# A change to a kernel

A Trainium2 kernel in Tile for eight cores. Each change is traced through the code before it is run; then its result is given, and at the end why.

## The inputs

From the reference program:

~~~python
D_MODEL = 1024
BATCH = 1
SEQ = 1024
DEPTH = 1
CHUNK = 64
N_PREV_CHUNKS = 8
BAND_CHUNKS = N_PREV_CHUNKS + 1
N_HEADS = 16
HEAD_DIM = 64
D_ATTN = N_HEADS * HEAD_DIM
D_CONV = D_MODEL
CONV_WIDTH = 3
MAX_REL = 256
D_FF = 4 * D_MODEL
N_BRANCHES = 2
EPS = 1e-6
NEG_INF = -1e30
kernel_name = "chunk_causal_hybrid_attn_shortconv_block"
_drawn_inputs = setup_float32
def setup_float32(seed: int = 0) -> dict:
    key = jax.random.key(0)
    ks = jax.random.split(key, 20)
    f32 = jnp.float32
    d_in = 3 * D_ATTN + 3 * D_CONV
    return {
        "x": jax.random.normal(ks[0], (BATCH, SEQ, D_MODEL), f32),
        "norm1_g": 1.0 + 0.05 * jax.random.normal(ks[1], (D_MODEL,), f32),
        "w_in": jax.random.normal(ks[2], (D_MODEL, d_in), f32) * D_MODEL ** -0.5,
        "q_norm_g": 1.0 + 0.05 * jax.random.normal(ks[3], (HEAD_DIM,), f32),
        "k_norm_g": 1.0 + 0.05 * jax.random.normal(ks[4], (HEAD_DIM,), f32),
        "rel_bias": 0.5 * jax.random.normal(ks[5], (N_HEADS, 2 * MAX_REL + 1), f32),
        "conv_w": jax.random.normal(ks[6], (CONV_WIDTH, D_CONV), f32) * CONV_WIDTH ** -0.5,
        "conv_b": 0.02 * jax.random.normal(ks[7], (D_CONV,), f32),
        "w_attn_proj": jax.random.normal(ks[8], (D_ATTN, D_MODEL), f32) * D_ATTN ** -0.5,
        "w_conv_proj": jax.random.normal(ks[9], (D_CONV, D_MODEL), f32) * D_CONV ** -0.5,
        "w_gate": jax.random.normal(ks[10], (D_MODEL, N_BRANCHES * D_MODEL), f32) * D_MODEL ** -0.5,
        "b_gate": 0.02 * jax.random.normal(ks[11], (N_BRANCHES * D_MODEL,), f32),
        "w_out": jax.random.normal(ks[12], (D_MODEL, D_MODEL), f32) * D_MODEL ** -0.5,
        "norm2_g": 1.0 + 0.05 * jax.random.normal(ks[13], (D_MODEL,), f32),
        "w_up": jax.random.normal(ks[14], (D_MODEL, D_FF), f32) * D_MODEL ** -0.5,
        "w_down": jax.random.normal(ks[15], (D_FF, D_MODEL), f32) * D_FF ** -0.5,
    }
def setup_float32(seed=0):
    import zlib
    import numpy as np
    out = dict(_drawn_inputs(seed))
    spreads = {}
    factors = {'q_norm_g': 8.0, 'k_norm_g': 8.0, 'conv_b': 5.523, 'b_gate': 8.0}
    for name, (base, spread) in spreads.items():
        noise = np.random.default_rng([zlib.crc32(name.encode()), seed]).standard_normal(out[name].shape)
        drawn = base * np.exp(spread * noise) if base else spread * noise
        out[name] = __import__('jax').numpy.asarray(drawn.astype(out[name].dtype))
    for name, factor in factors.items():
        out[name] = (out[name] * factor).astype(out[name].dtype)
    return out
def setup_inputs():
    return {k: jnp.asarray(v).astype(jnp.bfloat16) for k, v in setup_float32(0).items()}
~~~

## The kernel

This version passes the check below.

~~~python
import concourse.bass as bass
from concourse import mybir
from concourse.masks import make_identity
from concourse.kernels.custom_comms.mesh import (
    tile_mesh_allgather_device,
    tile_mesh_alltoall_device,
)
AF = mybir.ActivationFunctionType
ALU = mybir.AluOpType
BF = mybir.dt.bfloat16
F32 = mybir.dt.float32
GROUPS = [list(range(8))]
EPS = 1e-6
NEG = -1e30
def input_shard_spec():
    every = ("core_a", "core_b", "hbm")
    return {
        "rel_bias": (every, None),
        "conv_w": (None, every),
        "conv_b": (every,),
        "w_gate": (None, every),
        "b_gate": (every,),
    }
def kernel(tc, ins, outs):
    nc = tc.nc
    x, w_in = ins["x"][0], ins["w_in"]
    out = outs[0][0]
    with (
        tc.sbuf_pool(name="const", bufs=1) as cp,
        tc.sbuf_pool(name="work", bufs=2) as wp,
        tc.sbuf_pool(name="weights", bufs=14) as wc,
        tc.psum_pool(name="ps", bufs=2) as ps,
    ):
        def dep(inst, prev, kind, reason):
            tc.add_manual_dep(inst.ins, prev.ins.name,
                              mybir.DependencyInfo(kind, mybir.DependencyReason.DATA), reason=reason)
        bulk = []
        def load(dst, src, behind=None):
            d = nc.sync.dma_start(out=dst, in_=src)
            if behind:
                dep(d, behind, mybir.DependencyClass.Sync, "leave the queue to the exchange")
            depth = 6 if len(bulk) < 18 else 3
            if len(bulk) >= depth:
                dep(d, bulk[-depth], mybir.DependencyClass.Sync, "load pacing")
            bulk.append(d)
        def slot(name):
            return wc.tile([128, 4096], BF, name=name, tag="wch")
        pid = nc.sync.partition_id()
        ppid = nc.gpsimd.partition_id()
        xts = []
        xall = wp.tile([128, 8192], BF, name="xall", tag="xall", bufs=1)
        win_t = [slot("wqkv"), slot("wconv")]
        win = [t[:, 0:3072].rearrange("p (k j c) -> p k j c", k=8, j=3) for t in win_t]
        def load_x(i):
            t = xall[:, i * 1024:(i + 1) * 1024]
            load(t, x[i * 128:(i + 1) * 128, :])
            xts.append(t)
        def load_win(j, a, b):
            load(win[j // 3][:, a:b, j % 3, :],
                 w_in[a * 128:b * 128, bass.ds(pid * 128 + j * 1024, 128)].rearrange("(k p) c -> p k c", p=128))
        load_x(0)
        load_x(1)
        load_win(0, 0, 4)
        load_win(1, 0, 4)
        load_x(2)
        load_win(0, 4, 8)
        load_win(1, 4, 8)
        load_x(3)
        load_win(2, 0, 8)
        for i in range(4, 8):
            load_x(i)
        for j in (4, 5, 3):
            load_win(j, 0, 8)
        wg = [t[:, 3072:4096].rearrange("p (k c) -> p k c", k=4) for t in win_t]
        for a in range(2):
            load(wg[a], ins["w_gate"][a * 512:(a + 1) * 512, :].rearrange("(k p) c -> p k c", p=128))
        x_own = cp.tile([128, 1024], BF, name="x_own")
        def chunk(src, behind=None):
            t = slot("wch")
            p, a, b = src.shape
            v = t[:].rearrange("p (a b) -> p a b", a=a)
            load(v[:, 0:a // 2], src[:, 0:a // 2], behind)
            load(v[:, a // 2:a], src[:, a // 2:a])
            return v
        wz = cp.tile([128, 128], BF, name="wz")
        nc.vector.memset(wz[:], 0.0)
        warm = cp.tile([128, 1], F32, name="warm")
        nc.scalar.activation(warm[:], wz[:, 0:1], AF.Exp)
        prm = cp.tile([22, 128], BF, name="prm")
        nc.scalar.dma_start(out=prm[0:8, :], in_=ins["norm1_g"][:].rearrange("(k p) -> k p", p=128))
        wacc = ps.tile([128, 512], F32, name="wacc", tag="acc")
        for _ in range(36):
            nc.tensor.matmul(wacc[:, 0:128], lhsT=wz[:], rhs=wz[:], start=True, stop=True)
        half = cp.tile([128, 4], F32, name="half")
        nc.vector.memset(half[:], -0.5)
        qn = [cp.tile([128, 3, 128], BF, name=f"qn{b}") for b in range(2)]
        sqs = [cp.tile([128, 4, 65], F32, name=f"sqs{b}") for b in range(2)]
        for b in range(2):
            nc.vector.memset(qn[b][:, 0:2, :], 0.0)
            nc.vector.memset(sqs[b][:, :, 64:65], EPS)
        U = cp.tile([128, 1026], BF, name="U")
        nc.vector.memset(U[:, 0:2], 0.0)
        rbs = cp.tile([2, 512], BF, name="rbs")
        nc.gpsimd.dma_start(out=rbs[:, 0:384], in_=ins["rel_bias"][:, 129:513])
        ident = cp.tile([128, 128], BF, name="ident")
        make_identity(nc, ident[:])
        qkb = cp.tile([128, 2, 64], BF, name="qkb")
        nc.gpsimd.dma_start(out=qkb[:, 0, :], in_=ins["q_norm_g"][:].unsqueeze(0).to_broadcast([128, 64]))
        nc.gpsimd.dma_start(out=qkb[:, 1, :], in_=ins["k_norm_g"][:].unsqueeze(0).to_broadcast([128, 64]))
        nc.vector.tensor_copy(out=rbs[:, 384:512], in_=rbs[:, 383:384].to_broadcast([2, 128]))
        brev = wp.tile([128, 640], F32, name="brev", tag="t", bufs=3)[:].bitcast(BF)
        brev = brev[:, 0:768].rearrange("p (h j) -> p h j", h=2)
        def load_brev():
            for h in range(2):
                r = rbs[h:h + 1, :]
                nc.gpsimd.dma_start(out=brev[:, h, :],
                                    in_=bass.AP(r.tensor, r.offset, [list(r.ap[0]), [1, 128], [1, 384]]))
        prmT = cp.tile([128, 22], F32, name="prmT")
        g1, g2, bgt, cw, cb = prmT[:, 0:8], prmT[:, 8:16], prmT[:, 16:18], prmT[:, 18:21], prmT[:, 21:22]
        hbg = cp.tile([128, 2], F32, name="hbg")
        prm_src = [(8, 16, ins["norm2_g"][:].rearrange("(k p) -> k p", p=128)),
                   (16, 18, ins["b_gate"][:].rearrange("(k p) -> k p", p=128)),
                   (18, 21, ins["conv_w"][:, :]), (21, 22, ins["conv_b"][:].unsqueeze(0))]
        def load_prm():
            a, b, src = prm_src.pop(0)
            nc.gpsimd.dma_start(out=prm[a:b, :], in_=src)
        def prm_T(a, b):
            ptp = ps.tile([128, 1024], BF, name="ptp", tag="att")
            nc.tensor.transpose(ptp[:, 0:b], prm[0:b, :], ident[0:b, 0:b])
            nc.vector.tensor_copy(out=prmT[:, a:b], in_=ptp[:, a:b])
            if b > 16:
                nc.vector.tensor_scalar(out=hbg[:], in0=bgt, scalar1=0.5, scalar2=None, op0=ALU.mult)
        snd_c = cp.tile([128, 8, 128], BF, name="snd_c")
        snd_a = cp.tile([128, 8, 128], BF, name="snd_a")
        hT = wp.tile([128, 8, 1024], BF, name="hT", tag="hT", bufs=1)
        dgs, pss = {}, {}
        def norm1(i):
            ss = wp.tile([128, 2], F32, name="ss", tag="ss", bufs=5)
            nc.scalar.activation(snd_a[:].rearrange("p a b -> p (a b)"), xts[i], AF.Square, scale=1.0 / 32, accum_out=ss[:, 0:1])
            nc.gpsimd.tensor_scalar(out=ss[:, 1:2], in0=ss[:, 0:1], scalar1=EPS, scalar2=None, op0=ALU.add)
            nc.gpsimd.tensor_tensor(out=ss[:, 1:2], in0=ss[:, 1:2], in1=half[:, 0:1], op=ALU.pow)
            dgs[i] = ss
        def diag(i):
            dg = wp.tile([128, 128], BF, name="dg", tag="dg", bufs=2)
            nc.vector.tensor_scalar(out=dg[:], in0=ident[:], scalar1=dgs[i][:, 1:2], scalar2=None, op0=ALU.mult)
            dgs[i] = dg
        def make_hT_mm(i):
            tp = ps.tile([128, 8, 128], F32, name="htp", tag="sc")
            for k in range(8):
                nc.tensor.matmul(tp[:, k, :], lhsT=xts[i][:, k * 128:(k + 1) * 128], rhs=dgs[i][:], start=True, stop=True)
            pss["h", i] = tp
        def make_hT_out(i):
            tp = pss["h", i]
            nc.vector.tensor_tensor(out=hT[:, :, i * 128:(i + 1) * 128], in0=tp[:],
                                    in1=g1.unsqueeze(2).to_broadcast([128, 8, 128]), op=ALU.mult)
        QKT = cp.tile([128, 3, 1024], BF, name="QKT")
        V = cp.tile([128, 8, 128], BF, name="V")
        gqk = cp.tile([128, 64], F32, name="gqk")
        VA = 3
        def qkv_mm(i):
            acc = ps.tile([128, 512], F32, name="qkv", tag="acc")
            n = 256 if i < VA else 384
            for k in range(8):
                nc.tensor.matmul(acc[:, 0:n], lhsT=hT[:, k, i * 128:(i + 1) * 128],
                                 rhs=win[0][:, k].rearrange("p j c -> p (j c)")[:, 0:n], start=(k == 0), stop=(k == 7))
            pss[i] = acc
        def v_first():
            acc = ps.tile([128, 1024], BF, name="vacc", tag="att")[:].bitcast(F32)
            for i in range(VA):
                for k in range(8):
                    nc.tensor.matmul(acc[:, i * 128:(i + 1) * 128], lhsT=hT[:, k, i * 128:(i + 1) * 128],
                                     rhs=win[0][:, k, 2, :], start=(k == 0), stop=(k == 7))
            nc.scalar.copy(V[:, 0:VA, :], acc[:, 0:VA * 128].rearrange("p (a b) -> p a b", a=VA))
        rqs = {}
        def qkv_sq(i):
            acc, sq = pss[i], sqs[i % 2]
            nc.scalar.activation(sq[:, :, 0:64], acc[:, 0:256].rearrange("p (a b) -> p a b", a=4), AF.Square, scale=0.125)
            if i >= VA:
                nc.scalar.copy(V[:, i, :], acc[:, 256:384])
            rq = wp.tile([128, 4], F32, name="rq", tag="rq", bufs=3)
            rqs[i] = rq
        def qkv_sum(i):
            rq, sq = rqs[i], sqs[i % 2]
            nc.vector.tensor_reduce(out=rq[:], in_=sq[:], axis=mybir.AxisListType.X, op=ALU.add)
            nc.gpsimd.tensor_tensor(out=rq[:], in0=rq[:], in1=half[:], op=ALU.pow)
        def qk_norm(i):
            acc, q, rq = pss[i], qn[i % 2], rqs[i]
            for h in range(2):
                nc.vector.scalar_tensor_tensor(out=q[:, h, h * 64:(h + 1) * 64], in0=acc[:, h * 64:(h + 1) * 64],
                                               scalar=rq[:, h:h + 1], in1=gqk[:], op0=ALU.mult, op1=ALU.mult)
            nc.vector.tensor_tensor(out=q[:, 2, :].rearrange("p (h d) -> p h d", h=2),
                                    in0=acc[:, 128:256].rearrange("p (h d) -> p h d", h=2),
                                    in1=rq[:, 2:4].unsqueeze(2).to_broadcast([128, 2, 64]), op=ALU.mult)
        def qk_T(i):
            tp = ps.tile([128, 1024], BF, name="qkt", tag="att")
            for j in range(3):
                nc.tensor.transpose(tp[:, j * 128:(j + 1) * 128], qn[i % 2][:, j, :], ident[:])
            nc.scalar.copy(QKT[:, :, i * 128:(i + 1) * 128], tp[:, 0:384].rearrange("p (j t) -> p j t", j=3))
        bias = cp.tile([128, 2, 640], BF, name="bias")
        def make_bias():
            nc.gpsimd.tensor_copy(out=bias[:, :, 256:640], in_=brev[:, :, ::-1])
            nc.gpsimd.tensor_copy(out=bias[:, :, 0:256], in_=brev[:, :, 383:384].to_broadcast([128, 2, 256]))
            nc.gpsimd.memset(bias[0:64, :, 576:640], NEG)
            nc.gpsimd.memset(bias[64:128, :, 0:64], NEG)
        rcv_c = cp.tile([128, 8, 128], BF, name="rcv_c")
        rcv_a = cp.tile([128, 8, 128], BF, name="rcv_a")
        snd_g = cp.tile([128, 8, 256], BF, name="snd_g")
        rcv_g = cp.tile([128, 16, 128], BF, name="rcv_g")
        cst = {}
        def proj_T(w, j, th, early, mid=None):
            if early:
                acc = ps.tile([128, 1024], F32, name="cacc", tag="sc")[:, 0:512]
            else:
                acc = ps.tile([128, 512], F32, name="cacc", tag="acc")[:]
            for k in range(8):
                nc.tensor.matmul(acc, lhsT=w[k // 4][:, k % 4, j * 128:(j + 1) * 128], rhs=hT[:, k, th * 512:(th + 1) * 512],
                                 start=(k == 0), stop=(k == 7))
                if k == 3:
                    yield
                    if mid:
                        mid()
                    yield
            yield
            cst["acc"] = acc
        wcn = [win_t[1][:, a * 1536:(a + 1) * 1536].rearrange("p (k c) -> p k c", k=4) for a in range(2)]
        def conv_cg(th, early=False):
            yield from proj_T(wcn, 1, th, early)
            cgs = wp.tile([128, 512], F32, name="cgs", tag="f512", bufs=3)
            nc.scalar.copy(cgs[:], cst["acc"])
            cst["cg"] = cgs
        def conv_xc(th, early=False):
            yield from proj_T(wcn, 2, th, early)
            o = th * 512
            nc.vector.tensor_tensor(out=U[:, 2 + o:2 + o + 512], in0=cst["acc"], in1=cst["cg"][:], op=ALU.mult)
            t1 = wp.tile([128, 512], F32, name="t1", tag="f512", bufs=3)
            nc.gpsimd.tensor_scalar(out=t1[:], in0=U[:, o + 2:o + 514], scalar1=cw[:, 2:3], scalar2=cb,
                                    op0=ALU.mult, op1=ALU.add)
            cst["t1"] = t1
        def conv_bg(th, early=False):
            o = th * 512
            def taps():
                t1 = cst["t1"]
                nc.vector.scalar_tensor_tensor(out=t1[:], in0=U[:, o + 1:o + 513], scalar=cw[:, 1:2], in1=t1[:],
                                               op0=ALU.mult, op1=ALU.add)
                nc.vector.scalar_tensor_tensor(out=t1[:], in0=U[:, o:o + 512], scalar=cw[:, 0:1], in1=t1[:],
                                               op0=ALU.mult, op1=ALU.add)
            yield from proj_T(wcn, 0, th, early, taps)
            nc.vector.tensor_tensor(out=snd_c[:, th * 4:th * 4 + 4, :].rearrange("p a b -> p (a b)"),
                                    in0=cst["acc"], in1=cst["t1"][:], op=ALU.mult)
            if th == 1:
                tile_mesh_alltoall_device(tc, rcv_c[:], snd_c[:], "R p S f -> S p R f", replica_groups=GROUPS, stream="c")
        def gate(j, th):
            yield from proj_T(wg, j, th, False)
            tg = wp.tile([128, 512], F32, name="tg", tag="f512", bufs=3)
            nc.scalar.activation(tg[:], cst["acc"], AF.Tanh, bias=hbg[:, j:j + 1], scale=0.5)
            nc.gpsimd.tensor_scalar(out=snd_g[:, th * 4:th * 4 + 4, j * 128:(j + 1) * 128],
                                    in0=tg[:].rearrange("p (a b) -> p a b", a=4), scalar1=0.5, scalar2=0.5,
                                    op0=ALU.mult, op1=ALU.add)
            if j == 1 and th == 1:
                tile_mesh_alltoall_device(tc, rcv_g[:].rearrange("p (r j) f -> p r (j f)", r=8), snd_g[:],
                                          "R p S f -> S p R f", replica_groups=GROUPS, stream="g")
        def drain(g):
            for _ in g:
                pass
        def step(g):
            if g is not None:
                next(g, None)
        def span(qb):
            nk = min(qb + 1, 5)
            return nk, nk * 128
        def score_mm(qb):
            nk, W = span(qb)
            k0 = (qb + 1 - nk) * 128
            scs = []
            for h in range(2):
                sc = ps.tile([128, 1024], F32, name="sc", tag="sc")
                for a in range(0, W, 512):
                    n = min(512, W - a)
                    nc.tensor.matmul(sc[:, a:a + n], lhsT=QKT[:, h, qb * 128:(qb + 1) * 128],
                                     rhs=QKT[:, 2, k0 + a:k0 + a + n], start=True, stop=True)
                scs.append(sc)
            return dict(qb=qb, sc=scs, t=[], nm=[], P=[], rs=wp.tile([128, 2], F32, name="rsum", tag="rsum", bufs=3))
        def score_max(st, h):
            nk, W = span(st["qb"])
            t = wp.tile([128, 640], F32, name="t", tag="t", bufs=3)
            nm = wp.tile([128, 1], F32, name="nm", tag="nm", bufs=4)
            nc.vector.tensor_tensor_reduce(out=t[:, 0:W], in0=st["sc"][h][:, 0:W], in1=bias[:, h, 640 - W:640],
                                           scale=-1.0, scalar=3e38, op0=ALU.add, op1=ALU.min, accum_out=nm[:])
            st["t"].append(t)
            st["nm"].append(nm)
        def score_exp(st, h):
            nk, W = span(st["qb"])
            P = wp.tile([128, 640], BF, name="P", tag="P", bufs=4)
            nc.scalar.activation(P[:, 0:W], st["t"][h][:, 0:W], AF.Exp, bias=st["nm"][h][:], scale=-1.0,
                                 accum_out=st["rs"][:, h:h + 1])
            st["P"].append(P)
        def out_T(st):
            qb = st["qb"]
            tp = ps.tile([128, 512], F32, name="ot", tag="acc")[:].bitcast(BF)
            nc.tensor.transpose(tp[:, 0:128], st["ob"][:].rearrange("p h d -> p (h d)"), ident[:])
            nc.scalar.copy(snd_a[:, qb, :], tp[:, 0:128])
        def attend(pst, st, nst, fill, whole):
            qb = st["qb"]
            nk, W = span(qb)
            if nst:
                score_max(nst, 0)
            if pst:
                out_T(pst)
            at, PTs = [], []
            for h in range(2):
                at.append(ps.tile([128, 1024], BF, name="att", tag="att"))
                for j in range(nk):
                    nc.tensor.transpose(at[h][:, j * 128:(j + 1) * 128], st["P"][h][:, j * 128:(j + 1) * 128], ident[:])
                PTs.append(wp.tile([128, 640], BF, name="PT", tag="PT"))
            nc.vector.tensor_copy(out=PTs[0][:, 0:W], in_=at[0][:, 0:W])
            nc.scalar.copy(PTs[1][:, 0:W], at[1][:, 0:W])
            if nst:
                score_max(nst, 1)
                score_exp(nst, 0)
                score_exp(nst, 1)
            step(fill)
            if whole:
                step(fill)
                step(fill)
            o = at[0][:, 768:1024].bitcast(F32)
            for h in range(2):
                for j in range(nk):
                    nc.tensor.matmul(o[:, h * 64:(h + 1) * 64], lhsT=PTs[h][:, j * 128:(j + 1) * 128],
                                     rhs=V[:, qb + 1 - nk + j, h * 64:(h + 1) * 64],
                                     start=(j == 0), stop=(j == nk - 1))
            rr = wp.tile([128, 2], F32, name="rr", tag="rr")
            nc.vector.reciprocal(rr[:], st["rs"][:])
            st["ob"] = ob = wp.tile([128, 2, 64], BF, name="ob", tag="ob")
            nc.vector.tensor_tensor(out=ob[:], in0=o.rearrange("p (h d) -> p h d", h=2),
                                    in1=rr[:].unsqueeze(2).to_broadcast([128, 2, 64]), op=ALU.mult)
            step(fill)
        wcv = []
        first_mm = []
        def proj_own(w, rcv, a, tag):
            acc = ps.tile([128, 512 if tag == "acc" else 1024], F32, name="pacc", tag=tag)
            acc = acc[:, 0:512].rearrange("p (a b) -> p a b", a=4)
            for j in range(4):
                for k in range(8):
                    mm = nc.tensor.matmul(acc[:, j, :], lhsT=w[k // 4][:, k % 4, (a * 4 + j) * 128:(a * 4 + j + 1) * 128],
                                     rhs=rcv[:, k, :], start=(k == 0), stop=(k == 7))
                    if rcv is rcv_a and not first_mm:
                        first_mm.append(mm)
                yield
            cst["acc"] = acc
        bg1, g00, g10 = conv_bg(1), gate(0, 0), gate(1, 0)
        fills = [conv_cg(1), conv_xc(1), bg1, bg1, g00, g00, g10, g10]
        early = [conv_cg(0, True), conv_xc(0, True), conv_bg(0, True)]
        with tc.manual_schedule():
            norm1(0)
            norm1(1)
            load_brev()
            diag(0)
            prm_T(0, 8)
            st = pst = None
            for s in range(11):
                if s < 8:
                    make_hT_mm(s)
                if 3 <= s:
                    qk_T(s - 3)
                if s + 2 < 8:
                    norm1(s + 2)
                if s in (1, 2, 3):
                    make_hT_out(s)
                if s + 1 < 8:
                    diag(s + 1)
                if s < 8 and s not in (1, 2, 3):
                    make_hT_out(s)
                if s == 1:
                    nc.vector.scalar_tensor_tensor(out=gqk[:], in0=qkb[:, 0, :], scalar=0.125, in1=qkb[:, 1, :],
                                                   op0=ALU.mult, op1=ALU.mult)
                if 2 <= s < 10:
                    qk_norm(s - 2)
                if 1 <= s < 9:
                    qkv_mm(s - 1)
                    if s == VA:
                        v_first()
                    qkv_sq(s - 1)
                    qkv_sum(s - 1)
                if 4 <= s < 10:
                    step(early[(s - 4) // 2])
                    step(early[(s - 4) // 2])
                if 1 <= s < 5:
                    load_prm()
                if s == 5:
                    make_bias()
                if s == 6:
                    prm_T(8, 22)
                if s == 8:
                    st = score_mm(0)
                    for h in range(2):
                        score_max(st, h)
                        score_exp(st, h)
                if s >= 9:
                    nst = score_mm(s - 8)
                    attend(pst, st, nst, fills[s - 9], True)
                    pst, st = st, nst
            nc.gpsimd.tensor_copy(out=x_own[:], in_=xall[:, bass.ds(ppid * 1024, 1024)])
        def rows(w, n):
            r = 1024 // n
            return [chunk(ins[w][k * r:(k + 1) * r, :].rearrange("(k p) c -> p k c", p=128)) for k in range(n)]
        wcv.extend(rows("w_conv_proj", 2))
        wat = rows("w_attn_proj", 2)
        wou = rows("w_out", 2)
        late = wp.tile([128, 8192], BF, name="late", tag="xall", bufs=1)
        def part(a, n):
            return late[:, a * 128:(a + n) * 128].rearrange("p (a b) -> p a b", a=n)
        uT, mc, mT, x2T = part(0, 32), part(32, 8), part(40, 8), part(48, 8)
        x2 = late[:, 7168:8192]
        ENG = mybir.EngineType
        with tc.manual_schedule(engines={ENG.PE, ENG.Activation, ENG.DVE}):
            for qb in range(2, 8):
                nst = score_mm(qb + 1) if qb < 7 else None
                attend(pst, st, nst, fills[qb], False)
                pst, st = st, nst
            out_T(pst)
        tile_mesh_alltoall_device(tc, rcv_a[:], snd_a[:], "R p S f -> S p R f", replica_groups=GROUPS, stream="a")
        with tc.manual_schedule(engines={ENG.PE}):
            for g in (gate(0, 1), gate(1, 1)):
                drain(g)
            ycs = []
            for a in range(2):
                drain(proj_own(wcv, rcv_c, a, "acc"))
                ycs.append(cst["acc"])
            ya = None
            for a in range(2):
                drain(proj_own(wat, rcv_a, a, "sc"))
                s = slice(a * 4, a * 4 + 4)
                nc.vector.tensor_tensor(out=mc[:, s, :], in0=ycs[a], in1=rcv_g[:, 8 + a * 4:12 + a * 4, :], op=ALU.mult)
                m1 = wp.tile([128, 4, 128], BF, name="m1", tag="m1")
                nc.vector.tensor_tensor(out=m1[:], in0=cst["acc"], in1=rcv_g[:, s, :], op=ALU.mult)
                nc.vector.tensor_tensor(out=mT[:, s, :], in0=m1[:], in1=mc[:, s, :], op=ALU.add)
        wu = [chunk(ins["w_up"][:, c * 512:(c + 1) * 512].rearrange("(k p) f -> p k f", p=128)) for c in range(8)]
        ss2 = cp.tile([128, 4], F32, name="ss2")
        xo = ps.tile([128, 2, 512], F32, name="xo", tag="sc")
        def out_mm(n, ks):
            for k in ks:
                nc.tensor.matmul(xo[:, n, :], lhsT=mT[:, k, :], rhs=wou[k // 4][:, k % 4, n * 512:(n + 1) * 512],
                                 start=(k == 0), stop=(k == 7))
        def up_mm(acc, c, ks):
            for f in range(4):
                for k in ks:
                    nc.tensor.matmul(acc[:, f * 128:(f + 1) * 128], lhsT=wu[c][:, k, f * 128:(f + 1) * 128],
                                     rhs=x2T[:, k, :], start=(k == 0 and f == 0), stop=(k == 7 and f == 3))
        def x2_add(n):
            cs = slice(n * 512, (n + 1) * 512)
            nc.vector.tensor_tensor(out=x2[:, cs], in0=xo[:, n, :], in1=x_own[:, cs], op=ALU.add)
        def x2_T(n):
            tp = ps.tile([128, 1024], BF, name="x2t", tag="att")
            for k in range(4):
                nc.tensor.transpose(tp[:, k * 128:(k + 1) * 128], x2[:, (n * 4 + k) * 128:(n * 4 + k + 1) * 128], ident[:])
            ks = slice(n * 4, n * 4 + 4)
            nc.vector.tensor_tensor(out=x2T[:, ks, :], in0=tp[:, 0:512].rearrange("p (a b) -> p a b", a=4),
                                    in1=g2[:, ks].unsqueeze(2).to_broadcast([128, 4, 128]), op=ALU.mult)
        uaccs = [ps.tile([128, 512], F32, name="uacc", tag="acc") for _ in range(2)]
        with tc.manual_schedule(engines={ENG.PE, ENG.DVE}):
            out_mm(0, range(8))
            x2_add(0)
            out_mm(1, range(4))
            x2_T(0)
            out_mm(1, range(4, 8))
            x2_add(1)
            up_mm(uaccs[0], 0, range(4))
            x2_T(1)
            up_mm(uaccs[1], 1, range(4))
            up_mm(uaccs[0], 0, range(4, 8))
            up_mm(uaccs[1], 1, range(4, 8))
        for n in range(2):
            nc.scalar.activation(snd_c[:, n * 4:n * 4 + 4, :].rearrange("p a b -> p (a b)"), x2[:, n * 512:(n + 1) * 512], AF.Square, accum_out=ss2[:, n:n + 1])
        r2 = cp.tile([128, 1], F32, name="r2")
        nc.vector.tensor_tensor(out=ss2[:, 2:3], in0=ss2[:, 0:1], in1=ss2[:, 1:2], op=ALU.add)
        nc.vector.tensor_scalar(out=ss2[:, 3:4], in0=ss2[:, 2:3], scalar1=1.0 / 1024, scalar2=EPS,
                                op0=ALU.mult, op1=ALU.add)
        nc.vector.reciprocal(r2[:], ss2[:, 3:4])
        for c in range(8):
            if c < 2:
                acc = uaccs[c]
            else:
                acc = ps.tile([128, 512], F32, name="uacc", tag="acc")
                up_mm(acc, c, range(8))
            r = wp.tile([128, 512], F32, name="r", tag="f512", bufs=3)
            nc.scalar.activation(r[:], acc[:], AF.Relu)
            nc.vector.tensor_tensor(out=uT[:, c * 4:c * 4 + 4, :].rearrange("p a b -> p (a b)"), in0=r[:], in1=r[:],
                                    op=ALU.mult)
        wds = [[chunk(ins["w_down"][c * 2048:(c + 1) * 2048, b * 256:(b + 1) * 256].rearrange("(k p) f -> p k f", p=128),
                      first_mm[0] if b == 0 and c == 0 else None) for c in range(2)] for b in range(4)]
        full_t = wp.tile([128, 8192], BF, name="full", tag="hT", bufs=1)
        pieces = ((0, 256), (256, 256), (512, 256), (768, 128), (896, 128))
        fulls = [full_t[:, 8 * c0:8 * (c0 + w)].rearrange("p (r f) -> p r f", r=8) for c0, w in pieces]
        with tc.collective(replica_groups=GROUPS, shared_outs=fulls, sems=len(pieces)) as cc:
            for (c0, w), full, sem in zip(pieces, fulls, cc.sems):
                cs = slice(c0, c0 + w)
                acc = ps.tile([128, 512], F32, name="dacc", tag="acc")
                for kk in range(32):
                    nc.tensor.matmul(acc[:, 0:w], lhsT=uT[:, kk, :],
                                     rhs=wds[c0 // 256][kk // 16][:, kk % 16, c0 % 256:c0 % 256 + w],
                                     start=(kk == 0), stop=(kk == 31))
                ob = wp.tile([128, 256], BF, name="obuf", tag="obuf", bufs=5)
                nc.vector.scalar_tensor_tensor(out=ob[:, 0:w], in0=acc[:, 0:w], scalar=r2[:], in1=x2[:, cs],
                                               op0=ALU.mult, op1=ALU.add)
                inc = cc.remote_dma_broadcast_einops(full, ob[:, 0:w], remote_sem=sem, repeat="R p f -> S p R f")
                cc.wait_inc(sem, inc, acquire=[full])
                nc.scalar.dma_start(out=out[:, cs].rearrange("(r p) f -> p r f", p=128), in_=full)
~~~

## The check

Each version is built for the chip and then run in the instruction-level simulator with its race detector on. The run must end, and the outputs must be finite and agree with the reference within bounds. A version can fail by a data race, a semaphore race, a deadlock, NaN or inf, wrong values, a read of memory that it has not written, or a refusal by the build. The simulator fills memory that was never written with NaN and refuses most reads of bytes that still belong to an earlier tile. Tile gives a tile its slot at its first write; tiles of one tag take their slots in the order in which the code first writes them, while other ready work may be reordered; a deadlock over slots is found when the kernel is built.

## Change 1, to the kernel above

~~~diff
--- before.py
+++ after.py
@@ -71,9 +71,9 @@
             load_x(i)
         for j in (4, 5, 3):
             load_win(j, 0, 8)
-        wg = [t[:, 3072:4096].rearrange("p (k c) -> p k c", k=4) for t in win_t]
-        for a in range(2):
-            load(wg[a], ins["w_gate"][a * 512:(a + 1) * 512, :].rearrange("(k p) c -> p k c", p=128))
+        wg_t = cp.tile([128, 2, 4, 256], BF, name="wg")
+        wg = [wg_t[:, a] for a in range(2)]
+        load(wg_t[:].rearrange("p a k c -> p (a k) c"), ins["w_gate"][:, :].rearrange("(k p) c -> p k c", p=128))
         x_own = cp.tile([128, 1024], BF, name="x_own")
         def chunk(src, behind=None):
             t = slot("wch")
@@ -204,8 +204,6 @@
             nc.gpsimd.memset(bias[64:128, :, 0:64], NEG)
         rcv_c = cp.tile([128, 8, 128], BF, name="rcv_c")
         rcv_a = cp.tile([128, 8, 128], BF, name="rcv_a")
-        snd_g = cp.tile([128, 8, 256], BF, name="snd_g")
-        rcv_g = cp.tile([128, 16, 128], BF, name="rcv_g")
         cst = {}
         def proj_T(w, j, th, early, mid=None):
             if early:
@@ -253,11 +251,12 @@
             yield from proj_T(wg, j, th, False)
             tg = wp.tile([128, 512], F32, name="tg", tag="f512", bufs=3)
             nc.scalar.activation(tg[:], cst["acc"], AF.Tanh, bias=hbg[:, j:j + 1], scale=0.5)
-            nc.gpsimd.tensor_scalar(out=snd_g[:, th * 4:th * 4 + 4, j * 128:(j + 1) * 128],
+            nc.gpsimd.tensor_scalar(out=part(0, 16).rearrange("p (s j) f -> p s (j f)", j=2)[:, th * 4:th * 4 + 4, j * 128:(j + 1) * 128],
                                     in0=tg[:].rearrange("p (a b) -> p a b", a=4), scalar1=0.5, scalar2=0.5,
                                     op0=ALU.mult, op1=ALU.add)
             if j == 1 and th == 1:
-                tile_mesh_alltoall_device(tc, rcv_g[:].rearrange("p (r j) f -> p r (j f)", r=8), snd_g[:],
+                tile_mesh_alltoall_device(tc, part(16, 16).rearrange("p (r j) f -> p r (j f)", r=8),
+                                          part(0, 16).rearrange("p (s j) f -> p s (j f)", s=8),
                                           "R p S f -> S p R f", replica_groups=GROUPS, stream="g")
         def drain(g):
             for _ in g:
@@ -349,7 +348,8 @@
             cst["acc"] = acc
         bg1, g00, g10 = conv_bg(1), gate(0, 0), gate(1, 0)
         fills = [conv_cg(1), conv_xc(1), bg1, bg1, g00, g00, g10, g10]
-        early = [conv_cg(0, True), conv_xc(0, True), conv_bg(0, True)]
+        cg0, xc0, bg0 = conv_cg(0, True), conv_xc(0, True), conv_bg(0, True)
+        early_at = {4: (cg0,), 5: (cg0, xc0), 6: (xc0, bg0), 7: (bg0,)}
         with tc.manual_schedule():
             norm1(0)
             norm1(1)
@@ -362,10 +362,12 @@
                     make_hT_mm(s)
                 if 3 <= s:
                     qk_T(s - 3)
-                if s + 2 < 8:
+                if s + 2 < 8 and s not in (1, 2):
                     norm1(s + 2)
                 if s in (1, 2, 3):
                     make_hT_out(s)
+                if s == 2:
+                    qkv_sum(0)
                 if s + 1 < 8:
                     diag(s + 1)
                 if s < 8 and s not in (1, 2, 3):
@@ -380,16 +382,19 @@
                     if s == VA:
                         v_first()
                     qkv_sq(s - 1)
-                    qkv_sum(s - 1)
-                if 4 <= s < 10:
-                    step(early[(s - 4) // 2])
-                    step(early[(s - 4) // 2])
+                    if s in (1, 2):
+                        norm1(s + 2)
+                    if s > 1:
+                        qkv_sum(s - 1)
+                if s == 6:
+                    prm_T(8, 22)
+                for e in early_at.get(s, ()):
+                    step(e)
+                    step(e)
                 if 1 <= s < 5:
                     load_prm()
                 if s == 5:
                     make_bias()
-                if s == 6:
-                    prm_T(8, 22)
                 if s == 8:
                     st = score_mm(0)
                     for h in range(2):
@@ -409,6 +414,7 @@
         late = wp.tile([128, 8192], BF, name="late", tag="xall", bufs=1)
         def part(a, n):
             return late[:, a * 128:(a + n) * 128].rearrange("p (a b) -> p a b", a=n)
+        rcv_g = part(16, 16)
         uT, mc, mT, x2T = part(0, 32), part(32, 8), part(40, 8), part(48, 8)
         x2 = late[:, 7168:8192]
         ENG = mybir.EngineType
@@ -417,16 +423,15 @@
                 nst = score_mm(qb + 1) if qb < 7 else None
                 attend(pst, st, nst, fills[qb], False)
                 pst, st = st, nst
+            drain(gate(0, 1))
             out_T(pst)
         tile_mesh_alltoall_device(tc, rcv_a[:], snd_a[:], "R p S f -> S p R f", replica_groups=GROUPS, stream="a")
         with tc.manual_schedule(engines={ENG.PE}):
-            for g in (gate(0, 1), gate(1, 1)):
-                drain(g)
+            drain(gate(1, 1))
             ycs = []
             for a in range(2):
                 drain(proj_own(wcv, rcv_c, a, "acc"))
                 ycs.append(cst["acc"])
-            ya = None
             for a in range(2):
                 drain(proj_own(wat, rcv_a, a, "sc"))
                 s = slice(a * 4, a * 4 + 4)
@@ -436,10 +441,10 @@
                 nc.vector.tensor_tensor(out=mT[:, s, :], in0=m1[:], in1=mc[:, s, :], op=ALU.add)
         wu = [chunk(ins["w_up"][:, c * 512:(c + 1) * 512].rearrange("(k p) f -> p k f", p=128)) for c in range(8)]
         ss2 = cp.tile([128, 4], F32, name="ss2")
-        xo = ps.tile([128, 2, 512], F32, name="xo", tag="sc")
+        xo = [ps.tile([128, 1024], F32, name="xo", tag="sc") for _ in range(2)]
         def out_mm(n, ks):
             for k in ks:
-                nc.tensor.matmul(xo[:, n, :], lhsT=mT[:, k, :], rhs=wou[k // 4][:, k % 4, n * 512:(n + 1) * 512],
+                nc.tensor.matmul(xo[n][:, 0:512], lhsT=mT[:, k, :], rhs=wou[k // 4][:, k % 4, n * 512:(n + 1) * 512],
                                  start=(k == 0), stop=(k == 7))
         def up_mm(acc, c, ks):
             for f in range(4):
@@ -448,7 +453,7 @@
                                      rhs=x2T[:, k, :], start=(k == 0 and f == 0), stop=(k == 7 and f == 3))
         def x2_add(n):
             cs = slice(n * 512, (n + 1) * 512)
-            nc.vector.tensor_tensor(out=x2[:, cs], in0=xo[:, n, :], in1=x_own[:, cs], op=ALU.add)
+            nc.vector.tensor_tensor(out=x2[:, cs], in0=xo[n][:, 0:512], in1=x_own[:, cs], op=ALU.add)
         def x2_T(n):
             tp = ps.tile([128, 1024], BF, name="x2t", tag="att")
             for k in range(4):
~~~

### Trace

1. The diff in order.
   - `wg` leaves columns 3072:4096 of the two `wch` slots for a new const tile `wg_t` [128, 2, 4, 256], filled by one load.
   - `snd_g` and `rcv_g` leave the const pool. The gate output goes to `part(0,16)` and the exchange lands in `part(16,16)`, both inside `late` (tag `xall`, bufs=1).
   - The early conv generators move from s=4..9 to s=4..7.
   - `norm1(3)` and `norm1(4)` move behind `qkv_sq`, and `qkv_sum(0)` moves to s=2.
   - `prm_T(8, 22)` goes before the early steps of s=6.
   - `gate(0, 1)` is drained before the last `out_T`.
   - `xo` becomes two tiles of tag `sc`.

2. Gate weights. The shard of `w_gate` is [1024, 256]. The load writes `(a k)` = 8 blocks of 256, block a*4+k', and `proj_T` reads `w[k // 4][:, k % 4, ...]`, so k=5 reads wg_t[:,1,1], which is block 5 and rows 640:768. Both sides are [128, 8, 256] bf16. Const grows by 4096 bytes per partition and loses 4096 + 4096, so space shrinks. `win_t` keeps only columns 0:3072: `win` and `wcn` cover 2*1536 = 3072, so nothing else used the removed part.

3. Does one load fewer, or an earlier release of `win_t`, upset the weight slots? There are 14 slots: 2 win, 6 for the three `rows`, 8 for wu. So wu[6] and wu[7] wait for the win slots. Those now end with the qkv/V matmuls and `conv_bg(1)` instead of the last gate. That wait becomes weaker, and the pacing index `bulk[-depth]` only points backwards. No cycle arises.

4. norm1 order. s=0 makes norm1(2). s=1 makes diag(2), qkv_sq(0), norm1(3). s=2 makes diag(3), qkv_sq(1), norm1(4). s=3 makes norm1(5), diag(4). Every `dgs[i]` is a statistics tile before its diag. On ACT, norm1(3) now stands behind qkv_sq(0), which needs qkv_mm(0), which needs hT block 0 from s=0. None of these needs norm1(3). Tag `ss` has five slots and at most three are live.

5. qkv_sum(0) comes at s=2, before `qk_norm(0)` at the same s, so `rqs[0]` is filled. `sqs[0]` is next written by qkv_sq(2) at s=3, after that sum. `if s > 1` skips only the s=1 call, so each block is summed exactly once. The third qkv accumulator at s=3 needs qk_norm(0) to have read the first, and it has, at s=2. On GpSimd the norm1(3) power precedes the sum power and does not wait on it.

6. Early conv, with four `next` calls per generator: k 0..3; the mid hook; k 4..7; then the tail.
   - cg0: two calls at s=4, two at s=5.
   - xc0: two at s=5, two at s=6.
   - bg0: two at s=6, two at s=7.

   The tuple order puts cg0's tail (which sets `cst["cg"]`) before xc0 starts, and xc0's tail (U and `cst["t1"]`) before bg0's second call runs `taps`. Each tail consumes `cst["acc"]` immediately after setting it, so the interleaving cannot swap accumulators.

7. Are the inputs there that early? th=0 reads hT columns 0:512, blocks 0..3; block 3 is written at s=3 and cg0 starts at s=4. Conv weights are loads j=4, 5, 3, which wait on no compute. `cw` and `cb` are read at s=6 by xc0's tail. With the old position of `prm_T(8, 22)` they would be unwritten, but the diff emits it before the early loop of s=6. The four `load_prm` calls run at s=1..4, so all 22 rows are loaded first. This closes on the moved line.

8. PSUM tag `sc`, two slots, first-write order: htp4, cg, htp5, xc, htp6, bg, htp7, then the two scores.
   - htp5 follows the release of htp4 by `make_hT_out(4)` at s=4.
   - xc uses a slot freed by cg's ACT copy or by make_hT_out(5), both earlier in code at s=5.
   - bg follows the U write or make_hT_out(6).
   - htp7 takes the remaining slot.
   - The scores at s=8 follow make_hT_out(7) and bg0's `snd_c` write at s=7.

   On DVE at s=6 the order is hT_out(6), prm copy, U write, taps. The taps wait for GpSimd's t1, which stands behind `make_bias` from s=5. `make_bias` needs only `brev`. No wait points forward.

9. Tag `f512`, three slots: cgs0, t1, cgs1, t1 and then the tg tiles. cgs0 ends at the U write and t1 at bg0's end, now sooner. `prm_T`'s `att` tile follows qkt(3), released by its ACT copy. Both hold.

10. The riskiest change is `late`. Are `part` and `late` defined when a gate tail first runs? fills[0] and fills[1], at s=9 and 10, are cg1 and xc1. g00 has its first two calls at qb=4 and its tail at qb=5, inside the second schedule block, after `def part`. The names resolve. `late` takes its slot at that first GpSimd write, after `xall` is released. The last `xall` reader is the `x_own` copy, also GpSimd and earlier in code. No later reader of `xall` exists, so no slot cycle forms.

11. Index check. `part(0,16)` with j=2 gives [128, 8, 256]; the slice th*4:th*4+4 by j*128 gives [128, 4, 128], equal to `tg` rearranged. All four gates fill 8*256 columns before the exchange reads them. The receive view `p (r j) f` places core r's block j at r*2+j, so blocks 0..7 are branch 0 and 8..15 branch 1, as the m1 and mc reads expect. The GpSimd operands are SBUF only, which matters because the Trainium skill's PSUM page bars GpSimd from PSUM.

12. Overlaps inside `late`, in columns: send 0:2048, receive 2048:4096, mc 4096:5120, mT 5120:6144, x2T 6144:7168, x2 7168:8192. Only uT (0:4096) overlaps the exchange. Its writes come after the up matmuls, which need mT, which needs both halves of `rcv_g`. All `rcv_g` reads and uT writes are on DVE, within one tile whose overlapping accesses Tile orders. uT must also wait until the outgoing transfer has read the send half; that is an ordinary recorded write-after-read on the exchange's source.

13. Can a fast peer write columns 2048:4096 while this core still reads `xall` there? The exchange's ready handshake lies in code not printed. Printed facts: the output is a view of a tile whose slot was acquired by an earlier GpSimd write, and the exchange is traced after it. A collective waits for its peers' ready signals, and Tile supplies the slot dependency. No printed line breaks it, though this stays the main residual risk.

14. `drain(gate(0, 1))` before `out_T`: tag `acc` order is g10, gate(0,1), ot, gate(1,1), two paccs. Each gate accumulator ends with its tanh, so two slots suffice. Exchange a still precedes exchange g, and g still fires in gate(1,1), the last gate. fills[7] finishes g10 before this point.

15. `xo`: two `sc` slots, released by the two m1 reads of pacc. out_mm(0) needs all of mT, hence both m1, before its last matmul. Every matmul and add now uses `xo[n][:, 0:512]`, one 2 KiB bank. Separate slots also keep x2_add(0) off the bank out_mm(1) writes. No old `xo[:, n, :]` remains.

16. Weighing: no fault was found in order, slots, shapes or names. The riskiest new access is the remote write into `part(16, 16)`, closed as far as printed by `late`'s slot following the `x_own` copy and by the exchange being traced after all four gate writes. The version is expected to pass.

Verdict before the run: it passes the check (chance of passing: 86 in 100).

### Result

The version passed the check.

## Why change 1 passed

A near version read memory that it had not written, or went out of bounds:

~~~text
concourse.bass_interp.WorkerFailure: Worker process crashed during simulation: 1 (exit code 1), 2 (exit code 1), 3 (exit code 1), 4 (exit code 1), 5 (exit code 1), 6 (exit code 1), 7 (exit code 1), 8 (exit code 1)
Worker 1 raised RuntimeError: Attempt to read data for sbuf tensor prmT_199 (id: 24) accessed memory that's uninitialized
(The other workers' errors are in this exception's `raised`, and on stderr.)
~~~

From that version to this one:

~~~diff
--- before.py
+++ after.py
@@ -387,4 +387,6 @@
                     if s > 1:
                         qkv_sum(s - 1)
+                if s == 6:
+                    prm_T(8, 22)
                 for e in early_at.get(s, ()):
                     step(e)
@@ -394,6 +396,4 @@
                 if s == 5:
                     make_bias()
-                if s == 6:
-                    prm_T(8, 22)
                 if s == 8:
                     st = score_mm(0)
~~~

The likeliest break was the earlier conv schedule. `early_at` finishes `xc0` at s=6, and its tail reads `scalar1=cw[:, 2:3], scalar2=cb`, columns 20 and 21 of `prmT`. Before s=6 only `prm_T(0, 8)` has run, and it copies columns 0:8. Columns 8:22 are first written by the `tensor_copy` in `prm_T(8, 22)`.

Tile orders a read behind writes traced earlier in the code, so the call must stand above the `step(e)` loop of s=6. This version has it there; the last of the four `load_prm` calls ran at s=4.

The near version differs only in that position: `prm_T(8, 22)` stood after the loop and after `make_bias`. Its message, "sbuf tensor prmT_199 ... accessed memory that's uninitialized", names the tile but not the reader. The reader is likely the `t1` `tensor_scalar` on GpSimd, the first code to use `cw` or `cb`.

The kernel before the change kept `prm_T(8, 22)` below its early steps too. There `early[(s - 4) // 2]` took `xc0` to its tail only at s=7, one trip after the copy.

The deciding rule, a read must be traced after the write that fills its bytes, comes from the code and the near version's message.

On a chip. No chip run of this version is shown, and a pass in the simulator leaves that open.

The trace in hindsight. The forecast was right. Step 7 decided it: "With the old position of `prm_T(8, 22)` they would be unwritten", which is what the near version's run shows.

One false step. Step 14 says "tag `acc` order is g10, gate(0,1), ot, gate(1,1)"; the last `attend` also runs `out_T(pst)` before the final steps of g10, so one `ot` tile lies between g10's first write and gate(0,1). Two slots still suffice.

Step 13 rested on the unprinted exchange; the pass settles that doubt for the simulator only.

To carry over. When a schedule change makes a generator's tail run in an earlier loop trip, list every constant that tail reads and check that the call that fills those columns is traced above it.
